# A change to a kernel

A Trainium2 kernel in raw Bass. Each change is traced through the code before it is run; then its result is given, and at the end why.

## The inputs

From the reference program:

~~~python
D_MODEL = 1024
BATCH = 1
SEQ = 256
DEPTH = 1
SB_HEADS = 8
SB_HEAD_DIM = 64
MLA_HEADS = 8
QK_NOPE_DIM = 64
QK_ROPE_DIM = 32
V_HEAD_DIM = 64
Q_LORA_RANK = 256
KV_LORA_RANK = 128
SB_WIDTH = SB_HEADS * SB_HEAD_DIM
MLA_WIDTH = MLA_HEADS * V_HEAD_DIM
D_MIX = SB_WIDTH + MLA_WIDTH
IN_COLS = 3 * SB_WIDTH + Q_LORA_RANK + KV_LORA_RANK + QK_ROPE_DIM
D_FF = 2816
CONV_WIDTH = 3
PLE_DIM = 256
Q_BLOCK = 128
ROPE_THETA = 10000.0
NORM_EPS = 1e-6
MAX_POS_OFFSET = 4096
CHUNK = 64
D_MIX_2 = D_MODEL
C_CONV = D_MIX_2 // 4
CONV_WIDTH_2 = 31
N_HEADS = 8
HEAD_DIM = 64
D_ATT = N_HEADS * HEAD_DIM
D_Q_LAT = 256
D_KV_LAT = 128
IDX_HEADS = 8
IDX_DIM = 64
TOPK_MAX = 256
C_POOL = D_MIX_2 // 4
POOL_WINDOWS = (2, 4, 8, 16)
POOL_GROUP = C_POOL // 4
N_GROUPS = 4
EXPERTS_PER_GROUP = 8
N_EXPERTS = N_GROUPS * EXPERTS_PER_GROUP
D_EXPERT = 512
MOE_BLOCK = 128
EPS = 1e-6
IN_SPLITS = (C_CONV, C_CONV, D_Q_LAT, D_KV_LAT, IDX_HEADS * IDX_DIM, IDX_DIM, IDX_HEADS, C_POOL)
def setup_inputs(seed=0):
    out = dict(first_inputs(seed))
    for name, value in second_inputs(seed + 1).items():
        if name != "x":
            out[name + "_2"] = value
    return out
def setup_inputs(seed=0):
    import zlib
    import numpy as np
    out = dict(_drawn_inputs(seed))
    spreads = {}
    factors = {'conv_b': 6.183,
     'g_ple_gate': 5.526,
     'b_ple_gate': 8.0,
     'norm1_g_2': 8.0,
     'conv_b_2': 52.749,
     'conv_ln_g_2': 8.0,
     'conv_ln_b_2': 50.986,
     'q_norm_g_2': 8.0,
     'kv_norm_g_2': 8.0,
     'w_uq_2': 3.159,
     'w_uk_2': 3.061,
     'pool_scale_2': 5.623,
     'norm2_g_2': 5.33,
     'router_g_b_2': 8.0,
     'router_e_b_2': 8.0}
    for name, (base, spread) in spreads.items():
        noise = np.random.default_rng([zlib.crc32(name.encode()), seed]).standard_normal(out[name].shape)
        drawn = base * np.exp(spread * noise) if base else spread * noise
        out[name] = __import__('jax').numpy.asarray(drawn.astype(out[name].dtype))
    for name, factor in factors.items():
        out[name] = (out[name] * factor).astype(out[name].dtype)
    return out
~~~

## The kernel

This version passes the check below. Parts that the changes do not touch are left out, as marked.

~~~python
import math
import concourse.bass as bass
from concourse import mybir
from contextlib import ExitStack
import numpy as np
F32 = mybir.dt.float32
F32R = mybir.dt.float32r
I32 = mybir.dt.int32
ALU = mybir.AluOpType
ACT = mybir.ActivationFunctionType
AX = mybir.AxisListType
S = 256
NE = 32
RING = 6
SLOT = 4096
# ... lines 16 to 18 left out
OUTSIDE = -3.0e38
# ... lines 20 to 31 left out
CON = {}
NCON = 0
for _n, _c in CONSTS:
    CON[_n] = (NCON, _c)
    NCON += _c
STREAMS = ["win", "wqkv", "wo", "wup", "wdown", "wple", "wgate", "modw", "win2", "wsm2", "wout2", "exps"]
class Queue:
    def __init__(self, sem, serial=False):
        self.sem, self.count, self.items, self.serial = sem, 0, [], serial
    def __call__(self, fn, *waits, inc=1):
        if self.serial and self.count:
            waits += ((self.sem, self.count),)
        self.items.append((waits, fn, self.sem if inc else None, 1))
        self.count += 1 if inc else 0
        return (self.sem, self.count)
    def dma(self, fn, sem, value, *waits):
        self.items.append((waits, fn, sem, 16))
        return (sem, value)
    def emit(self, eng):
        seen = {}
        def wait(w):
# ... lines 53 to 59 left out
            if v > seen.get(id(sem), 0):
                eng.wait_ge(sem, v)
                seen[id(sem)] = v
        for waits, fn, sem, by in self.items:
            for w in waits:
                wait(w)
            ins = fn(eng)
            if sem is not None:
                ins.then_inc(sem, by)
def build(nc, A, out):
    with ExitStack() as ctx:
        def sb(name, shape, dt=F32):
# ... lines 72 to 75 left out
        xT = sb("xT", [128, 2048])
        with nc.sbuf_tensor("fr_h", [128, 2048], F32R) as fr_h:
            pass
        hT = sb("hT", [128, 2048])
        sq = sb("sq", [128, 2048])
        yT = sb("yT", [128, 2048])
        with nc.sbuf_tensor("fr", [128, 17408], F32R) as fr:
            pass
        ar = sb("ar", [128, 17408])
        cols = sb("cols", [128, NCOLS])
        con = sb("con", [128, NCON])
        flag = sb("flag", [128, 1], I32)
        rb = sb("rb", [128, 2, S])
        sd = sb("sd", [128, 2, S])
        misc = sb("misc", [128, 384])
        ps = ctx.enter_context(nc.psum_tensor("ps", [128, 8, 512], F32))
# ... lines 92 to 96 left out
        def load(name, dst, src, *waits):
            return sp.dma(lambda e: e.dma_start(dst, src), sem(f"s_{name}"), 16, *waits)
        def col(name, k=0, n=1):
            o = COL[name][0] + k
            return cols[:, o:o + n]
# ... lines 102 to 104 left out
        def tile(buf, k, o=0):
            return buf[:, o + k * S:o + (k + 1) * S]
        def bank(b, lo=0, hi=512):
            return ps[:, b, lo:hi]
# ... lines 109 to 111 left out
        class Slot:
            def __init__(self, src, n, extra=None):
                if extra is not None:
                    at, name, waits = extra
                    self.i, self.mem = None, ar[:, at:at + n]
                    self.ready = load(name, self.mem, src, waits)
# ... lines 118 to 124 left out
            def ap(self, lo, n):
                return self.mem[:, lo:lo + n]
            def free(self, token):
                if self.i is not None:
                    freed[self.i] = token
        def stream(name, j, n=SLOT, extra=None):
            return Slot(A[name][j][:, 0:n], n, extra)
        read = [None] * 8
        nextb = [0]
        def take():
            b = nextb[0] % 8
            nextb[0] += 1
            return b
        def mm(o, l, r, start, stop, *waits, inc=0):
            return pe(lambda e: e.matmul(o, l, r, start=start, stop=stop, skip_group_check=True), *waits, inc=inc)
        def chain(o, pairs, *waits, first=True):
            n = len(pairs)
            for k, p in enumerate(pairs):
                t = mm(o, p[0], p[1], first and k == 0, k == n - 1, list(waits) if k == 0 else None,
                       p[2] if len(p) > 2 else None, inc=int(k == n - 1))
            return t
        def a_copy(o, i, *w, scale=1.0):
            return act(lambda e: e.activation(o, i, ACT.Copy, scale=scale), *w)
        def a_fn(o, i, f, *w, **kw):
            return act(lambda e: e.activation(o, i, f, **kw), *w)
        def v_copy(o, i, *w):
            return dve(lambda e: e.tensor_copy(o, i), *w)
        def v_tt(o, a, b, op, *w):
            return dve(lambda e: e.tensor_tensor(o, a, b, op), *w)
        def v_ts(o, a, s1, s2, op0, op1, *w):
            if op1 is None:
                return dve(lambda e: e.tensor_scalar(o, a, s1, None, op0), *w)
            return dve(lambda e: e.tensor_scalar(o, a, s1, s2, op0, op1), *w)
        def v_stt(o, a, s, b, op0, op1, *w):
# ... lines 159 to 177 stand in the diff
            return r, dve(lambda e: e.reciprocal(r, sd[:, which, :]), t)
        def apply_norm(dst, src, gain, nt, r, t_r, *waits, at=0):
            out_t = []
            for k in range(nt):
                out_t.append(v_stt(tile(dst, k, at), tile(src, k), gain(k), r, ALU.mult, ALU.mult, t_r, d_cols, *waits))
            return out_t
        class Norm:
# ... lines 185 to 187 left out
            def square(self, i, src, *waits):
                return a_fn(sq[:, i * 512:(i + 1) * 512], src, ACT.Square, self.t if i == 0 else None, *waits)
            def add(self, i, tok):
                for n in range(2):
                    k = 2 * i + n
                    self.t = mm(bank(self.b, 0, S), ones, tile(sq, k), k == 0, k == 7, tok, read[self.b] if k == 0 else None,
                                d_con, inc=int(n == 1))
            def end(self):
# ... lines 196 to 204 stand in the diff
                read[b] = t
# ... lines 206 to 298 stand in the diff
            v = ap.rearrange("p (h n) -> p h n", n=384)
            ts = []
            for h in range(2):
                x = v[:, h, :].rearrange("p (c t) -> p c t", t=128)[:, 0:3:2, :]
                ts.append(pool(lambda e, x=x: e.affine_select(out=x, in_=x, pattern=[[0, 2], [1, 128]], base=-1,
                               channel_multiplier=-1, compare_op=ALU.is_ge, fill=0.0), *w))
            return ts
        OB = (6, 7)
        def weighted(i, src, v, t_src, t_vv, obank):
            for par in range(2):
                h = 2 * i + par
                o = ps[64 * par:64 * par + 64, obank, (i % 2) * S:(i % 2) * S + S]
                mm(o, ar[:, v + 64 * h:v + 64 * h + 64], src[:, par * 384:par * 384 + 256], True, False,
                   t_src, t_vv, read[obank] if i % 2 == 0 else None)
                t = mm(o[:, 128:256], ar[:, v + 512 + 64 * h:v + 512 + 64 * h + 64], src[:, par * 384 + 256:par * 384 + 384],
                       False, True, inc=1)
            return t
        def two(b):
# ... lines 317 to 332 stand in the diff
            t_a = a_fn(a, a, ACT.Exp, t_a, scale=-1.0)
# ... lines 334 to 347 stand in the diff
            wt = pair(wT, i)
# ... lines 349 to 442 stand in the diff
                t1 = dve(lambda e: e.tensor_reduce(m[:, 0:2], s2[:, :, 0:128], AX.X, ALU.max), t, ptok.get(i - 2))
                t2 = dve(lambda e: e.tensor_reduce(m[:, 2:4], s2[:, :, 128:384], AX.X, ALU.max), t)
                t3 = v_ts(m[:, 4:8], m[:, 0:4], -scale, None, ALU.mult, None, t1, t2)
                te = []
# ... lines 447 to 452 left out
                tn = []
                for par in range(2):
                    for lo, hi, c in ((0, 128, par), (128, 384, 2 + par)):
                        x = s[:, par * 384 + lo:par * 384 + hi]
# ... lines 457 to 464 stand in the diff
                        o = ps[:, b + par, n * 128:n * 128 + 128]
# ... lines 466 to 483 stand in the diff
                q, k = qm + S * h, km + S * h
                mm(ps[:, b + par, 0:128], ar[0:96, q:q + 128], ar[0:96, k:k + 128], True, True,
                   t_qm, t_km, t_kmr, read[b], read[b + 1])
# ... lines 487 to 514 stand in the diff
                    b = take()
                    chain(bank(b, 0, S), tiles_of(w, 256 * i, src=src, toks=toks), w.ready, read[b])
# ... lines 517 to 534 stand in the diff
            return low(lo, src, hi.bitcast(F32), ALU.subtract, t)
        wp_n, wp_free = [0], [None] * 4
        def weight_parts(src, low, *waits):
# ... lines 538 to 541 left out
            return i, h, l, split(src, h, l, low, wp_free[i], tx if i >= 2 else None, *waits)
# ... lines 543 to 545 left out
        th = apply_norm(hT, xT, lambda k: col("g_pre_ffn", k), 8, r, t_r)
# ... lines 547 to 551 left out
        def activate(j, bs, t):
            bufs = []
# ... lines 554 to 597 left out
        DB = (4, 5, 6, 7)
        nm, sqd = Norm(0, 0), []
        for j in range(6):
            nk = 4 if j < 5 else 2
            w = stream("wdown", j, nk * 1024)
            for k in range(nk):
                f = 4 * j + k
                fh, fl = tile(fr, f, FH), tile(fr, f, FL)
                for m in range(8):
# ... lines 607 to 615 left out
                    if f == 21 and m % 2 == 1:
                        sqd.append(nm.square(m // 2, bank(DB[m // 2]), t))
            w.free(t)
# ... lines 619 to 625 stand in the diff
        w = stream("wple", 0, 2048)
        nextb[0] = 0
        t_e = []
# ... lines 629 to 636 left out
        nm = Norm(0, 5)
        banks, ts, sqd, tts = [], [], None, []
# ... lines 639 to 656 left out
        r, t_r = nm.end()
        nx, t_x = Norm(1, 6), []
# ... lines 659 to 678 left out
        qu, qabs, vd, score, rel = 3904, 4928, 6976, 8000, 8384
        work, madd = 10432, 10816
        pu, p2, p4, p8, p16, pmx = 11200, 11744, 12288, 12832, 13104, 13376
        sA, wT = 13888, 15424
# ... lines 683 to 685 left out
        th = modulated(1, 0, "norm1_g", r_x)
# ... lines 687 to 693 left out
        read[bg] = tg = a_fn(ar[:, ctmp:ctmp + 512], bank(bg), ACT.Sigmoid, t, t_x)
        upad = ar[:, up:up + 572].rearrange("p (c t) -> p c t", t=286)
        read[bv] = t_u = v_tt(upad[:, :, 30:286], bank(bv).rearrange("p (c t) -> p c t", t=S),
                              ar[:, ctmp:ctmp + 512].rearrange("p (c t) -> p c t", t=S), ALU.mult, tg, t, t_z)
# ... lines 698 to 723 left out
        bq, bk = take(), take()
        chain(bank(bq, 0, S), tiles_of(w, 0), w.ready, read[bq])
        t1 = chain(bank(bq, S, 512), tiles_of(w, 128))
# ... lines 727 to 729 left out
        read[bq] = t1 = a_copy(yT[:, 0:512], bank(bq), t1)
        tk = a_copy(yT[:, 512:768], bank(bk, 0, S), t)
        a_copy(ar[0:64, kiz:kiz + S], ps[0:64, bk, S:512], t, t_z2)
        read[bk] = t_ki = a_copy(ar[64:128, kiz + S:kiz + 512], ps[64:128, bk, S:512], t, t_z2)
# ... lines 734 to 736 left out
        chain(bank(b, 0, S), tiles_of(w, 0, ncol=264), w.ready, read[b])
        t = chain(bank(b, S, 512), tiles_of(w, 128, ncol=264))
        puv = ar[:, pu:pu + 544].rearrange("p (c t) -> p c t", t=272)
        read[b] = t_pu = a_copy(puv[:, :, 16:272], bank(b).rearrange("p (c t) -> p c t", t=S), t, t_z3)
# ... lines 741 to 746 left out
        read[b] = t_wi = a_copy(wi, ps[:, b, 0:16], t)
# ... lines 748 to 750 left out
        t2 = p_tt(pview(p2, 2)[:, :, 16:272], puv[:, :, 16:272], puv[:, :, 15:271], ALU.add, t_pu)
# ... lines 752 to 758 left out
        for lo, src, c in ((0, p2, 0), (64, p4, 0), (0, p8, 1), (64, p16, 1)):
# ... lines 760 to 764 left out
        r, t_r = norm_scale(yT[:, 0:512], 2, 256, 0, t1)
        t_cq = apply_norm(ar, yT, lambda k: col("q_norm", k), 2, r, t_r, at=cqn)
        r, t_r = norm_scale(yT[:, 512:768], 1, 128, 1, tk)
        t_ckv = v_stt(ar[:, ckvn:ckvn + S], yT[:, 512:768], col("kv_norm"), r, ALU.mult, ALU.mult, t_r)
        nextb[0] = 0
# ... lines 770 to 813 left out
        nextb[0] = 0
# ... lines 815 to 829 left out
        t_vd = []
# ... lines 831 to 840 left out
        def dsa_scores(i, b):
# ... lines 842 to 847 left out
        def dsa_mask(i, b, s, t, t_free):
# ... lines 849 to 853 left out
        def conv_norm():
            b = 6
            t = chain(bank(b, 0, S), [(ones, tile(ar, k, cacc)) for k in range(2)], tcv, read[b])
            read[b] = t = a_copy(rb[:, 0, :], bank(b, 0, S), t, t_cq, scale=1.0 / 256)
            tds = [v_tt(tile(ar, c, cacc), tile(ar, c, cacc), rb[:, 0, :], ALU.subtract, t) for c in range(2)]
            r, t_r = norm_scale(ar[:, cacc:cacc + 512], 2, 256, 1, tds, t_ckv)
            tds = [v_tt(tile(ar, c, cacc), tile(ar, c, cacc), r, ALU.mult, t_r) for c in range(2)]
# ... lines 861 to 871 stand in the diff
        for c in range(2):
            t_p = a_fn(tile(yT, 6 + c), bank(b, S * c, S * c + S), ACT.Copy, t, scale=col("pool_scale", c))
        read[b] = t_p
        t_arena = [t, t_at, tcv, t_pm]
        conv_norm()
        nextb[0] = 0
        toks = [t_mix[0], t_mix[1], t_at[0], t_at[0], t_at[1], t_at[1], t_p, t_p]
        banks, ts = project("wout2", yT, toks)
        nx, tt = Norm(1, take()), []
# ... lines 881 to 887 left out
        t_x = tt
        th = modulated(4, 3, "norm2_g", r_x)
        b = take()
        for j in range(2):
            t = chain(ps[:, b, 36 * j:36 * j + 36],
                      [(hT[:, k * S + 128 * j:k * S + 128 * j + 128], rw[:, 36 * k:36 * k + 36], th[k]) for k in range(8)], read[b], t_rw)
# ... lines 894 to 900 stand in the diff
            go += 2 * n
            return o
        go = 80
# ... lines 904 to 908 left out
        def softmax_small(x, n, t):
# ... lines 910 to 914 left out
            t1 = dve(lambda e: e.tensor_reduce(s_[:, :, 0], d, AX.X, ALU.add), t)
            t1 = dve(lambda e: e.reciprocal(s_, s_), t1)
            return d, v_tt(d, d, bc(s_, n), ALU.mult, t1)
        def first_max(p, n, t):
            m, t = rmax(p, t)
            k = alloc(n)
            t1 = v_tt(k, p, bc(m, n), ALU.is_equal, t)
# ... lines 922 to 945 left out
        t1 = v_tt(den, m1, m2, ALU.add, t)
        t1 = dve(lambda e: e.reciprocal(den, den), t1)
        t1 = v_tt(den, den, gmax, ALU.mult, t1)
        msk = alloc(8)
        t_msk = v_tt(msk, oh1, oh2, ALU.add, t)
        t2 = v_tt(oh1, oh1, bc(m1, 8), ALU.mult, t, t_msk)
        t3 = v_tt(oh2, oh2, bc(m2, 8), ALU.mult, t, t_msk)
        t2 = v_tt(oh1, oh1, oh2, ALU.add, t2, t3)
        t2 = v_tt(oh1, oh1, bc(den, 8), ALU.mult, t2, t1)
        G = alloc(32)
# ... lines 956 to 987 left out
        for lo, hi in ((0, 4), (4, 32)):
# ... lines 989 to 995 left out
        read[rk] = t
# ... lines 997 to 1081 left out
        tt = add_experts(t)
# ... lines 1083 to 1085 left out
        def overflow(pe, act, dve, sp):
# ... lines 1087 to 1093 left out
            def omm(o, l, r, start, stop, *waits, inc=0):
                return pe(lambda e: e.matmul(o, l, r, start=start, stop=stop, skip_group_check=True), *waits, inc=inc)
# ... lines 1096 to 1169 left out
        nextb[0] = 0
        r, t_r = norm_scale(xT[:, :], 8, 1024, 0, tt)
        tt = apply_norm(yT, xT, lambda k: col("final_g", k), 8, r, t_r)
# ... lines 1173 to 1194 left out
def _rows(w):
    k, n = w.shape
    return w.reshape(k // 128, 128, n).transpose(1, 0, 2)
# ... lines 1198 to 1203 left out
def lay_out(I):
    L = {k: np.asarray(v) for k, v in I.items()}
# ... lines 1206 to 1208 left out
    A = {}
# ... lines 1210 to 1235 left out
        for half in range(2):
# ... lines 1237 to 1241 left out
    }
    A["con"] = np.concatenate([np.asarray(consts[n_], np.float32) for n_, _ in CONSTS], 1)
    w = L["w_in"]
    kr = w[:, 1920:1952]
# ... lines 1246 to 1255 stand in the diff
    w = L["w_up"]
    A["wup"] = _slots([np.concatenate([w[:, 256 * i:256 * i + 256], w[:, 2816 + 256 * i:2816 + 256 * i + 256]], 1) for i in range(11)])
    A["wdown"] = _slots([L["w_down"][512 * i:512 * i + 512] for i in range(6)])
# ... lines 1259 to 1271 left out
    for g in range(4):
        lo = 64 * (g % 2)
# ... lines 1274 to 1278 left out
    for i, nm in enumerate(("exp_w1_2", "exp_w3_2")):
# ... lines 1280 to 1298 left out
~~~

## The check

Each version is built for the chip and then run in the instruction-level simulator with its race detector on. The run must end, and the outputs must be finite and agree with the reference within bounds. A version can fail by a data race, a semaphore race, a deadlock, NaN or inf, wrong values, a read of memory that it has not written, or a refusal by the build. The simulator fills memory that was never written with NaN and refuses most reads of bytes that still belong to an earlier tile.

## Change 1, to the kernel above

~~~diff
--- before.py
+++ after.py
@@ -159,19 +159,19 @@
             return dve(lambda e: e.scalar_tensor_tensor(out=o, in0=a, scalar=s, in1=b, op0=op0, op1=op1), *w)
         def p_tt(o, a, b, op, *w):
             return pool(lambda e: e.tensor_tensor(o, a, b, op), *w)
-        d_x = load("x", xT[:, :], A["xT"])
         d_cols = load("cols", cols[:, :], A["cols"])
+        d_x = [load(f"x{i}", xT[:, 1024 * i:1024 * i + 1024], A["xT"][:, 1024 * i:1024 * i + 1024]) for i in range(2)]
+        w_q = stream("win", 0)
         d_con = load("con", con[:, :], A["con"])
-        pos_i = sq[:, 1024:1024 + S].bitcast(I32)
+        pos_i = ar[:, 15360:15360 + S].bitcast(I32)
         d_pos = load("pos", pos_i, A["pos"])
         ident, ntri, ones = cn("ident"), cn("ntri"), cn("ones")
         eps = misc[:, 0:1]
         t_eps = dve(lambda e: e.memset(misc[:, 0:1], EPS))
-        t_half = dve(lambda e: e.memset(misc[:, 1:2], 0.0))
-        def norm_scale(src, nt, dim, which, *waits):
-            t = a_fn(sq[:, 0:nt * S], src, ACT.Square, *waits)
-            b = take()
-            t = chain(bank(b, 0, S), [(ones, tile(sq, k)) for k in range(nt)], t, read[b], d_con)
+        def norm_scale(src, nt, dim, which, *waits, at=0, b=None):
+            t = a_fn(sq[:, at:at + nt * S], src, ACT.Square, *waits)
+            b = take() if b is None else b
+            t = chain(bank(b, 0, S), [(ones, tile(sq, k, at)) for k in range(nt)], t, read[b], d_con)
             r = rb[:, which, :]
             t = a_fn(sd[:, which, :], bank(b, 0, S), ACT.Sqrt, t, t_eps, bias=eps, scale=1.0 / dim)
             read[b] = t
@@ -196,9 +196,9 @@
                 r, d = rb[:, self.which, :], sd[:, self.which, :]
                 read[self.b] = t = a_fn(d, bank(self.b, 0, S), ACT.Sqrt, self.t, t_eps, bias=eps, scale=1.0 / 1024)
                 return r, dve(lambda e: e.reciprocal(r, d), t)
-        def residual(src_banks, gain, r, t_r, nb):
+        def residual(src_banks, gain, r, t_r, nb, fill=()):
             nx = Norm(1, nb)
-            out = []
+            out, sqd = [], []
             for i, b in enumerate(src_banks):
                 for n in range(2):
                     t = v_stt(tile(yT, 2 * i + n), bank(b, n * S, n * S + S), gain(2 * i + n), r, ALU.mult, ALU.mult, t_r, d_cols)
@@ -206,93 +206,100 @@
                 o, y = xT[:, i * 512:(i + 1) * 512], yT[:, i * 512:(i + 1) * 512]
                 t = p_tt(o, o, y, ALU.add, t)
                 out.append(t)
-                nx.add(i, nx.square(i, o, t))
+                sqd.append(nx.square(i, o, t))
+            for j in fill:
+                mod_slot(j)
+            for i in range(4):
+                nx.add(i, sqd[i])
             return out, nx.end()
-        qz, kT, vS = 0, 2048, 3072
-        sA, sB, wT = 4096, 5632, 7168
-        qm, km, vm = 8704, 10752, 12800
-        qn, kvn, cosT, sinT, rt = 13824, 14336, 14592, 14848, 15104
+        qT, kT, vS = 0, 1024, 2048
+        sA, sB, wT = 3072, 4608, 6144
+        qm, km, vm = 7680, 9728, 11776
+        qn, kvn, cosT, sinT, rt = 12800, 13312, 13568, 13824, 14080
+        cond, modp, pA, rxo = 15104, 6144, 16384, 17152
         oT = hT
-        t_qz = pool(lambda e: e.memset(ar[:, qz:qz + 2048], 0.0))
-        R = slice(64, 96)
-        pf, kk, an = ar[R, rt:rt + S], ar[R, rt + S:rt + 2 * S], ar[R, rt + 2 * S:rt + 3 * S]
-        t = v_copy(pf, pos_i[R, :], d_pos)
-        t = v_ts(pf, pf, con[R, CON["freq"][0]:CON["freq"][0] + 1], None, ALU.mult, None, t, d_con)
+        def wide(ap, n):
+            return ap.rearrange("p (o t) -> p o t", o=1).broadcast_to([128, n, ap.shape[1]])
+        def by(ap, n):
+            return ap.rearrange("p (n t) -> p n t", t=n)
+        silu_c = misc[:, 8:16]
+        t_silu = a_fn(silu_c, col("c", 0, 8), ACT.Silu, d_cols)
+        t_cond = []
+        def spread_cond(*waits):
+            c = ar[:, cond:cond + 256]
+            t = pool(lambda e: e.memset(c, 0.0), *waits)
+            t_cond.append(pool(lambda e: e.tensor_copy(by(c, 32)[:, :, 0], silu_c), t, t_silu))
+        cm = yT[:, 1536:1920]
+        t = pool(lambda e: e.memset(cm, 0.0))
+        cmv = by(cm, 128)[:, 0:3:2, :]
+        t_cm = pool(lambda e: e.affine_select(out=cmv, in_=cmv, pattern=[[0, 2], [-1, 128]], base=0,
+                    channel_multiplier=1, compare_op=ALU.is_ge, fill=OUTSIDE), t)
+        th = []
+        for k in range(8):
+            th.append(v_ts(tile(hT, k), tile(xT, k), col("g_pre_mix", k), None, ALU.mult, None, d_x[k // 4], d_cols))
+        tsq = [a_fn(sq[:, 1024 * i:1024 * i + 1024], xT[:, 1024 * i:1024 * i + 1024], ACT.Square, d_x[i]) for i in range(2)]
+        def tiles_of(w, m, nt=8, ncol=512, width=128, src=None, toks=None, at=0):
+            src, toks = (hT, th) if src is None else (src, toks)
+            return [(w.ap(k * ncol + m, width), tile(src, k, at), toks[k]) for k in range(nt)]
+        R, R2, RS = slice(64, 96), slice(64, 128), slice(96, 128)
+        pf, kk, an = ar[R2, rt:rt + S], ar[R2, rt + S:rt + 2 * S], ar[R2, rt + 2 * S:rt + 3 * S]
+        t = v_copy(pf, pos_i[R2, :], d_pos)
+        t = v_ts(pf, pf, con[R2, CON["freq"][0]:CON["freq"][0] + 1], None, ALU.mult, None, t, d_con)
         t_ang = t
         C1, C2 = 6.28125, float(np.float32(round((2 * math.pi - 6.28125) * 2 ** 21) / 2 ** 21))
         C3 = 2 * math.pi - C1 - C2
         MAGIC = 12582912.0
-        t_tab = []
+        t_tab, t_an = [], None
         for name, add, dst in (("sin", 0.0, sinT), ("cos", 0.25, cosT)):
+            o = ar[R2, dst:dst + S]
             t = v_ts(kk, pf, 1.0 / (2 * math.pi), add, ALU.mult, ALU.add, t, t_ang)
             t = v_ts(kk, kk, MAGIC, MAGIC, ALU.add, ALU.subtract, t)
-            t = v_stt(an, kk, -C1, pf, ALU.mult, ALU.add, t)
-            t = v_stt(an, kk, -C2, an, ALU.mult, ALU.add, t)
-            t = v_stt(an, kk, -C3, an, ALU.mult, ALU.add, t)
-            t = v_ts(an, an, add * 2 * math.pi, 3.1415925, ALU.add, ALU.min, t)
-            t = v_ts(an, an, -3.1415925, None, ALU.max, None, t)
-            t = a_fn(ar[R, dst:dst + S], an, ACT.Sin, t)
-            if name == "sin":
-                t = v_ts(ar[R, dst:dst + S], ar[R, dst:dst + S], con[R, CON["sign"][0]:CON["sign"][0] + 1], None,
-                         ALU.mult, None, t)
+            t = v_stt(o, kk, -C1, pf, ALU.mult, ALU.add, t)
+            t = v_stt(o, kk, -C2, o, ALU.mult, ALU.add, t)
+            t = v_stt(o, kk, -C3, o, ALU.mult, ALU.add, t)
+            t = v_ts(o, o, add * 2 * math.pi, 3.1415925, ALU.add, ALU.min, t)
+            t = v_ts(o, o, -3.1415925, None, ALU.max, None, t)
             t_tab.append(t)
-        r, t_r = norm_scale(xT[:, :], 8, 1024, 0, d_x)
-        th = apply_norm(hT, xT, lambda k: col("g_pre_mix", k), 8, r, t_r)
-        def tiles_of(w, m, nt=8, ncol=512, width=128, src=None, toks=None, at=0):
-            src, toks = (hT, th) if src is None else (src, toks)
-            return [(w.ap(k * ncol + m, width), tile(src, k, at), toks[k]) for k in range(nt)]
-        w = stream("win", 0)
+        rx0 = ar[:, rxo:rxo + S]
+        b = 0
+        def x_stats():
+            t = chain(bank(0, 0, S), [(ones, tile(sq, k), tsq[k // 4]) for k in range(8)], d_con)
+            read[0] = t = a_fn(sd[:, 0, :], bank(0, 0, S), ACT.Sqrt, t, t_eps, bias=eps, scale=1.0 / 1024)
+            return dve(lambda e: e.reciprocal(rx0, sd[:, 0, :]), t)
+        chain(bank(4, 0, S), tiles_of(w_q, 0), w_q.ready)
+        t1 = chain(bank(4, S, 512), tiles_of(w_q, 128))
+        t_rx = x_stats()
+        chain(bank(5, 0, S), tiles_of(w_q, 256))
+        t2 = chain(bank(5, S, 512), tiles_of(w_q, 384))
+        w_q.free(t2)
         t_q = []
-        for j in range(2):
-            b = take()
-            chain(bank(b, 0, S), tiles_of(w, 256 * j), w.ready, read[b])
-            t = chain(bank(b, S, 512), tiles_of(w, 256 * j + 128))
-            for lo, hi, par in ((0, 64, 0), (64, 128, 1)):
-                dst = ar[lo:hi, qz:qz + 2048].rearrange("p (m e t) -> p m e t", e=2, t=S)[:, 2 * j:2 * j + 2, par, :]
-                src = ps[lo:hi, b, :].rearrange("p (m t) -> p m t", t=S)
-                t2 = a_copy(dst, src, t, t_qz, scale=0.125)
-            read[b] = t2
-            t_q.append(t2)
-        w.free(t)
+        for j, t in enumerate((t1, t2)):
+            o = ar[:, qT + 512 * j:qT + 512 * j + 512]
+            read[4 + j] = v_stt(by(o, S), by(bank(4 + j), S), 0.125, wide(rx0, 2), ALU.mult, ALU.mult, t, t_rx)
+            t_q.append(read[4 + j])
+        for i, dst in enumerate((sinT, cosT)):
+            o = ar[R2, dst:dst + S]
+            t_tab[i] = a_fn(o, o, ACT.Sin, t_tab[i])
+        o = ar[R2, sinT:sinT + S]
+        t_tab[0] = v_ts(o, o, con[R2, CON["sign"][0]:CON["sign"][0] + 1], None, ALU.mult, None, t_tab[0])
+        spread_cond()
+        def soft_tables():
+            act(lambda e: e.preload_act_table_set("natural_log_exp_and_others"), inc=0)
+        soft_tables()
         w = stream("win", 1)
         t_k = []
         for j in range(2):
-            b = take()
-            chain(bank(b, 0, S), tiles_of(w, 256 * j), w.ready, read[b])
+            b = 6 + j
+            chain(bank(b, 0, S), tiles_of(w, 256 * j), w.ready)
             t = chain(bank(b, S, 512), tiles_of(w, 256 * j + 128))
-            read[b] = v_copy(ar[:, kT + 512 * j:kT + 512 * (j + 1)], bank(b), t)
+            o = ar[:, kT + 512 * j:kT + 512 * (j + 1)]
+            read[b] = v_tt(by(o, S), by(bank(b), S), wide(rx0, 2), ALU.mult, t, t_rx)
             t_k.append(read[b])
         w.free(t)
-        w = stream("win", 2)
-        t_v = []
+        rcol = misc[:, 4:6]
         for j in range(2):
-            b = take()
-            t = chain(bank(b), [(hT[:, k * S + 128 * j:k * S + 128 * (j + 1)], w.ap(k * 512, 512), th[k]) for k in range(8)],
-                      w.ready, read[b])
-            read[b] = v_copy(ar[:, vS + 512 * j:vS + 512 * (j + 1)], bank(b), t)
-            t_v.append(read[b])
-        w.free(t)
-        w = stream("win", 3, 8 * 448)
-        bq, bk = take(), take()
-        chain(bank(bq, 0, S), tiles_of(w, 0, ncol=448), w.ready, read[bq])
-        t1 = chain(bank(bq, S, 512), tiles_of(w, 128, ncol=448))
-        chain(bank(bk, 0, S), tiles_of(w, 256, ncol=448), read[bk])
-        bkr = take()
-        chain(ps[R, bkr, 0:S], tiles_of(w, 384, ncol=448, width=32), read[bkr])
-        t2 = chain(ps[R, bkr, S:512], tiles_of(w, 416, ncol=448, width=32))
-        w.free(t2)
-        lat = yT
-        read[bq] = t1 = v_copy(lat[:, 0:512], bank(bq), t1)
-        read[bk] = tk = v_copy(lat[:, 512:768], bank(bk, 0, S), t2)
-        kr = ar[R, rt:rt + S]
-        kr2 = ar[R, rt + S:rt + 2 * S]
-        ta = v_tt(kr, ps[R, bkr, 0:S], ar[R, cosT:cosT + S], ALU.mult, t2, t_tab)
-        tb = v_tt(kr2, ps[R, bkr, S:512], ar[R, sinT:sinT + S], ALU.mult, t2)
-        read[bkr] = tb
-        t_kr = v_tt(kr, kr, kr2, ALU.add, ta, tb)
-        t_kmr = pool(lambda e: e.tensor_copy(
-            ar[R, km:km + 2048].rearrange("p (h t) -> p h t", t=S),
-            ar[R, rt:rt + S].rearrange("p (o t) -> p o t", o=1).broadcast_to([32, 8, S])), t_kr)
+            t = mm(ps[:, 1, j:j + 1], rx0[:, 128 * j:128 * j + 128], ones[:, 0:1], True, True, t_rx, inc=j)
+        read[1] = t_rc = v_ts(rcol, ps[:, 1, 0:2], 1.0 / 128, None, ALU.mult, None, t)
         def pair(buf, i, n=768):
             return ar[:, buf + (i % 2) * 768:buf + (i % 2) * 768 + n]
         def strict(ap, *w):
@@ -317,16 +324,17 @@
             return ps[:, b:b + 2, 0:384]
         def as2(ap):
             return ap.rearrange("p (h n) -> p h n", n=384)
-        z_done, c_done, w_done, pv_done, exp_done = {}, {}, {}, {}, {}
-        t_ob = []
+        z_done, c_done, w_done, pv_done, t_sps = {}, {}, {}, {}, {}
+        nones = misc[:, 128:256]
+        t_no = dve(lambda e: e.memset(misc[:, 128:256], -1.0))
         def sb_scores(i):
             b = 2 * (i % 2)
             for par in range(2):
-                h = 2 * i + par
-                k0 = kT + S * i
-                mm(ps[:, b + par, 0:256], ar[:, k0:k0 + 128], ar[:, qz + S * h:qz + S * h + S], True, True,
+                rows = slice(64 * par, 64 * par + 64)
+                k0, q0 = kT + S * i, qT + S * i
+                mm(ps[:, b + par, 0:256], ar[rows, k0:k0 + 128], ar[rows, q0:q0 + S], True, True,
                    read[b], read[b + 1], t_q, t_k)
-                t = mm(ps[:, b + par, 256:384], ar[:, k0 + 128:k0 + 256], ar[:, qz + S * h + 128:qz + S * h + S],
+                t = mm(ps[:, b + par, 256:384], ar[rows, k0 + 128:k0 + 256], ar[rows, q0 + 128:q0 + S],
                        False, True, inc=1)
             a, l = pair(sA, i), pair(sB, i)
             t_a = a_fn(as2(a), two(b), ACT.Abs, t, z_done.get(i - 2))
@@ -334,14 +342,14 @@
             t_a = a_fn(l, a, ACT.Ln, t_a, c_done.get(i - 2), bias=1.0)
             z_done[i] = t_a
             t_s = v_stt(as2(l), two(b), 0.0, as2(l), ALU.max, ALU.add, t_a)
-            return strict(l, t_s)
-        def sb_weights(i, t_sp):
+            t_sps[i] = [strict(l, t_s), t_no, d_con]
+        def sb_weights(i):
             b = 2 * (i % 2)
             l = pair(sB, i)
             for par in range(2):
                 o = ps[:, b + par, :]
                 x = l[:, par * 384:par * 384 + 384]
-                mm(o[:, 0:256], ntri, x[:, 0:256], False, False, t_sp)
+                mm(o[:, 0:256], ntri, x[:, 0:256], False, False, t_sps[i])
                 mm(o[:, 256:384], ntri, x[:, 256:384], False, False)
                 t = mm(o[:, 128:256], nones, x[:, 256:384], False, True, inc=1)
             c_done[i] = t
@@ -349,94 +357,127 @@
             t = a_fn(as2(wt), two(b), ACT.Exp, t, pv_done.get(i - 2))
             read[b] = read[b + 1] = t
             w_done[i] = strict(wt, t)
-        cond, modp = 16384, 16640
-        t_c0 = pool(lambda e: e.memset(ar[:, cond:cond + 256], 0.0))
-        t_c1 = a_fn(ar[:, cond:cond + 256].rearrange("p (k n) -> p k n", n=32)[:, :, 0], col("c", 0, 8), ACT.Silu, t_c0, d_cols)
+        def sb_values(i):
+            pv_done[i] = weighted(i, pair(wT, i), vS, w_done[i], t_v, OB[i // 2])
         mod = misc[:, 256:304]
-        t_mod = []
+        t_mod, part_of = [], {}
         def mod_slot(j):
             w = stream("modw", j)
-            b, mb = 4, 5
+            b = 4
             for k in range(8):
                 q = 32 * (k % 4)
                 t = mm(ps[q:q + 32, b, :], ar[:, cond + 32 * k:cond + 32 * k + 32], w.ap(k * 512, 512), k < 4, k >= 4,
-                       w.ready, t_c1, read[b], inc=int(k == 7))
+                       w.ready, t_cond[-1], read[b], inc=int(k == 7))
             w.free(t)
-            p = ar[:, modp:modp + 512]
-            read[b] = t = v_copy(p, bank(b), t, t_mod[-2] if len(t_mod) > 1 else None)
+            p = ar[:, modp + 512 * (j % 2):modp + 512 * (j % 2) + 512]
+            read[b] = t = v_copy(p, bank(b), t, part_of.get(j - 2))
+            part_of[j] = t
+            if j:
+                mod_sum(j - 1)
+        def mod_sum(j):
+            p, mb = ar[:, modp + 512 * (j % 2):modp + 512 * (j % 2) + 512], 5
             for i in range(4):
                 t = mm(ps[:, mb, i:i + 1], p[:, 128 * i:128 * i + 128], ones[:, 0:1], True, True,
-                       t, read[mb], inc=int(i == 3))
-            t_mod.append(t)
+                       part_of[j], read[mb], inc=int(i == 3))
+            part_of[j] = t
             read[mb] = t = v_tt(mod[:, 4 * j:4 * j + 4], ps[:, mb, 0:4], col("mod_b", 4 * j, 4), ALU.add, t, d_cols)
             t_mod.append(t)
-        nones = misc[:, 128:256]
-        t_no = dve(lambda e: e.memset(misc[:, 128:256], -1.0))
-        t_sps = {}
-        for i in range(6):
-            if i < 4:
-                t_sps[i] = sb_scores(i)
-            mod_slot(2 * i)
-            if 1 <= i < 5:
-                sb_weights(i - 1, [t_sps[i - 1], t_no, d_con])
-            mod_slot(2 * i + 1)
-            if i >= 2:
-                j = i - 2
-                pv_done[j] = weighted(j, pair(wT, j), vS, w_done[j], t_v, OB[j // 2])
-        t_osb = []
+        sb_scores(0)
+        sb_scores(1)
+        w = stream("win", 3, 8 * 448)
+        bq, bk, bkr = 4, 5, 6
+        chain(bank(bq, 0, S), tiles_of(w, 0, ncol=448), w.ready, read[bq])
+        t1 = chain(bank(bq, S, 512), tiles_of(w, 128, ncol=448))
+        chain(bank(bk, 0, S), tiles_of(w, 256, ncol=448), read[bk])
+        t2 = chain(ps[R2, bkr, 0:S], tiles_of(w, 384, ncol=448, width=64), read[bkr])
+        w.free(t2)
+        lat = yT
+        read[bq] = t1 = v_tt(by(lat[:, 0:512], S), by(bank(bq), S), wide(rx0, 2), ALU.mult, t1, t_rx)
+        read[bk] = tk = v_tt(lat[:, 512:768], bank(bk, 0, S), rx0, ALU.mult, t2)
+        kr = ar[R, rt:rt + S]
+        kr2 = ar[R, rt + S:rt + 2 * S]
+        ta = v_tt(kr, ps[R, bkr, 0:S], ar[R, cosT:cosT + S], ALU.mult, t2, t_tab)
+        tb = v_tt(kr2, ps[RS, bkr, 0:S], ar[RS, sinT:sinT + S], ALU.mult, t2)
+        read[bkr] = tb
+        t_kr = v_tt(kr, kr, kr2, ALU.add, ta, tb)
+        t_kr = v_tt(kr, kr, rx0[R, :], ALU.mult, t_kr)
+        t_kmr = pool(lambda e: e.tensor_copy(
+            ar[R, km:km + 2048].rearrange("p (h t) -> p h t", t=S),
+            ar[R, rt:rt + S].rearrange("p (o t) -> p o t", o=1).broadcast_to([32, 8, S])), t_kr)
+        sb_weights(0)
+        sb_weights(1)
+        w = stream("win", 2)
+        t_v = []
         for j in range(2):
-            read[OB[j]] = a_copy(oT[:, 512 * j:512 * j + 512], bank(OB[j]), pv_done[2 * j + 1])
-            t_osb.append(read[OB[j]])
-        nextb[0] = 0
-        r, t_r = norm_scale(lat[:, 0:512], 2, 256, 0, t1, t_osb)
+            b = 7 - j
+            t = chain(bank(b), [(hT[:, k * S + 128 * j:k * S + 128 * (j + 1)], w.ap(k * 512, 512), th[k]) for k in range(8)],
+                      w.ready, read[b])
+            read[b] = a_copy(ar[:, vS + 512 * j:vS + 512 * (j + 1)], bank(b), t, t_rc, scale=rcol[:, j:j + 1])
+            t_v.append(read[b])
+        w.free(t)
+        r, t_r = norm_scale(lat[:, 0:512], 2, 256, 0, t1, b=4)
+        r2, t_r2 = norm_scale(lat[:, 512:768], 1, 128, 1, tk, b=5, at=1024)
         t_qn = apply_norm(ar, lat, lambda k: col("g_q_lat", k), 2, r, t_r, at=qn)
-        r, t_r = norm_scale(lat[:, 512:768], 1, 128, 1, tk)
-        t_kvn = v_stt(ar[:, kvn:kvn + S], lat[:, 512:768], col("g_kv_lat"), r, ALU.mult, ALU.mult, t_r)
+        t_kvn = v_stt(ar[:, kvn:kvn + S], lat[:, 512:768], col("g_kv_lat"), r2, ALU.mult, ALU.mult, t_r2)
+        soft_tables()
+        sb_scores(2)
+        sb_scores(3)
+        sb_values(0)
+        sb_values(1)
         w = stream("wqkv", 0, 3072)
-        SWP, KVU = 768, 2048
-        t_qm, t_km = [], []
+        KVU = 2048
+        t_qm, t_km, t_osb = [], [], []
+        t_x2 = None
         for i in range(4):
-            b, b2 = take(), take()
+            b = 4 + i % 2
             for par in range(2):
                 h = 2 * i + par
-                chain(ps[0:96, b, par * S:par * S + S],
-                      [(w.ap(k * 1024 + 96 * h, 96), tile(ar, k, qn), t_qn[k]) for k in range(2)], w.ready, read[b])
-                t = chain(ps[R, b2, par * S:par * S + S],
-                          [(w.ap(k * 1024 + SWP + 32 * h, 32), tile(ar, k, qn)) for k in range(2)], read[b2])
+                t = chain(bank(b, par * S, par * S + S),
+                          [(w.ap(k * 1024 + 128 * h, 128), tile(ar, k, qn), t_qn[k]) for k in range(2)], w.ready, read[b])
             q2 = ar[:, qm + 512 * i:qm + 512 * i + 512]
             tq1 = a_copy(q2[0:64, :], ps[0:64, b, :], t)
             x1 = q2[R, :].rearrange("p (h t) -> p h t", t=S)
             o = rt + 2 * S
             x2 = ar[R, o:o + 512].rearrange("p (h t) -> p h t", t=S)
             cb = ar[R, cosT:cosT + S].rearrange("p (o t) -> p o t", o=1).broadcast_to([32, 2, S])
-            sb_ = ar[R, sinT:sinT + S].rearrange("p (o t) -> p o t", o=1).broadcast_to([32, 2, S])
-            ta = v_tt(x1, ps[R, b, :].rearrange("p (h t) -> p h t", t=S), cb, ALU.mult, t, tq1, t_tab)
-            tb = v_tt(x2, ps[R, b2, :].rearrange("p (h t) -> p h t", t=S), sb_, ALU.mult, t,
-                      t_qm[-1] if t_qm else t_kr)
-            read[b], read[b2] = ta, tb
-            t_qm.append(v_tt(x1, x1, x2, ALU.add, ta, tb))
+            sb_ = ar[RS, sinT:sinT + S].rearrange("p (o t) -> p o t", o=1).broadcast_to([32, 2, S])
+            ta = v_tt(x1, ps[R, b, :].rearrange("p (h t) -> p h t", t=S), cb, ALU.mult, t, t_tab)
+            tb = v_tt(x2, ps[RS, b, :].rearrange("p (h t) -> p h t", t=S), sb_, ALU.mult, t, t_x2)
+            read[b] = [tq1, ta, tb]
+            t_x2 = v_tt(x1, x1, x2, ALU.add, ta, tb)
+            t_qm += [tq1, t_x2]
+            if i == 0:
+                read[OB[0]] = a_copy(oT[:, 0:512], bank(OB[0]), pv_done[1])
+                t_osb.append(read[OB[0]])
+            if i == 1:
+                sb_weights(2)
+                sb_weights(3)
         for i in range(4):
-            b = take()
+            b = 4 + i % 2
+            t = chain(bank(b, 0, S), [(w.ap(KVU + 128 * i, 128), ar[:, kvn:kvn + S], t_kvn)], read[b])
             for par in range(2):
-                h = 2 * i + par
-                t = chain(ps[0:64, b, par * S:par * S + S], [(w.ap(KVU + 64 * h, 64), ar[:, kvn:kvn + S], t_kvn)], read[b])
-            read[b] = a_copy(ar[0:64, km + 512 * i:km + 512 * i + 512], ps[0:64, b, :], t)
+                o = ar[0:64, km + 512 * i + S * par:km + 512 * i + S * par + S]
+                read[b] = a_copy(o, ps[64 * par:64 * par + 64, b, 0:S], t)
             t_km.append(read[b])
         t_vm = []
         for j in range(2):
-            b = take()
+            b = 4 + j
             t = chain(bank(b), [(ar[:, kvn + 128 * j:kvn + 128 * j + 128], w.ap(KVU + 512, 512))], read[b])
             read[b] = v_copy(ar[:, vm + 512 * j:vm + 512 * j + 512], bank(b), t)
             t_vm.append(read[b])
         w.free(t)
-        def softmax_heads(score_pair, mask_pair, scale, v, t_vv, bufs, small):
+        sb_values(2)
+        sb_values(3)
+        read[OB[1]] = a_copy(oT[:, 512:1024], bank(OB[1]), pv_done[3])
+        t_osb.append(read[OB[1]])
+        def softmax_heads(score_pair, mask_pair, scale, v, t_vv, bufs, small, fill=None):
             sbuf, pbuf = bufs
             turned, done = {}, {}
             ptok = {}
             def part1(i):
                 b = 2 * (i % 2)
                 t = score_pair(i, b)
-                s = pair(sbuf, i)
+                s = sbuf[i % 2]
                 t = mask_pair(i, b, s, t, turned.get(i - 2))
                 m = small[:, (i % 2) * 16:(i % 2) * 16 + 16]
                 s2 = as2(s)
@@ -457,8 +498,8 @@
                         tn.append(v_ts(x, x, m[:, 12 + c:13 + c], None, ALU.mult, None, t4))
                 ptok[i] = tn
             def part2(i):
-                b = 4
-                s = pair(sbuf, i)
+                b = 2 * (i % 2)
+                s = sbuf[i % 2]
                 for par in range(2):
                     for n, lo in ((0, 0), (1, 128), (2, 256)):
                         x = s[:, par * 384 + lo:par * 384 + lo + 128]
@@ -466,18 +507,20 @@
                         t = pe(lambda e, x=x, o=o: e.transpose(o, x, ident), ptok[i], read[b], read[b + 1],
                                inc=int(par == 1 and n == 2))
                 turned[i] = t
-                p = pair(pbuf, i)
+                p = pbuf[i % 2]
                 read[b] = read[b + 1] = a_copy(as2(p), two(b), t, done.get(i - 2))
-                return read[b]
-            for i in range(6):
-                if i < 4:
-                    part1(i)
-                if 1 <= i < 5:
-                    turned[10 + i - 1] = part2(i - 1)
-                if i >= 2:
-                    j = i - 2
-                    done[j] = weighted(j, pair(pbuf, j), v, turned[10 + j], t_vv, OB[j // 2])
-            return done
+                turned[10 + i] = read[b]
+            def part3(i):
+                done[i] = weighted(i, pbuf[i % 2], v, turned[10 + i], t_vv, OB[i // 2])
+            for step, i in ((1, 0), (1, 1), (0, 0), (2, 0), (0, 1), (1, 2), (3, 0), (0, 2), (2, 1), (0, 3), (1, 3), (3, 1),
+                            (0, 4), (2, 2), (0, 5), (3, 2), (2, 3), (0, 6), (3, 3)):
+                if step:
+                    (part1, part2, part3)[step - 1](i)
+                elif fill:
+                    fill(i)
+                if (step, i) == (3, 1):
+                    yield done[1]
+            yield done[3]
         def mla_scores(i, b):
             for par in range(2):
                 h = 2 * i + par
@@ -487,28 +530,28 @@
                 t = mm(ps[:, b + par, 128:384], ar[0:96, q + 128:q + 256], ar[0:96, k:k + 256], True, True, inc=1)
             return t
         def mla_mask(i, b, s, t, t_free):
-            t = a_copy(as2(s), two(b), t, t_free)
+            t = v_tt(as2(s), two(b), wide(cm, 2), ALU.add, t, t_free, t_cm)
             read[b] = read[b + 1] = t
-            ts = []
-            for par in range(2):
-                x = s[:, par * 384:par * 384 + 384].rearrange("p (c t) -> p c t", t=128)[:, 0:3:2, :]
-                ts.append(pool(lambda e, x=x: e.affine_select(out=x, in_=x, pattern=[[0, 2], [-1, 128]], base=0,
-                               channel_multiplier=1, compare_op=ALU.is_ge, fill=OUTSIDE), t))
-            return ts
+            return t
         small = misc[:, 16:48]
-        done = softmax_heads(mla_scores, mla_mask, 96 ** -0.5, vm, t_vm, (sA, wT), small)
+        tg = []
+        def sb_group():
+            r, t_r = norm_scale(oT[:, 0:1024], 4, 512, 0, t_osb, b=5)
+            soft_tables()
+            tg.extend(apply_norm(hT, hT, lambda k: col("g_grp", k), 4, r, t_r))
+        def mla_fill(i):
+            if i == 1:
+                sb_group()
+            elif i < 6:
+                mod_slot(i - (i > 1))
         t_om = []
-        for j in range(2):
-            read[OB[j]] = a_copy(oT[:, 1024 + 512 * j:1024 + 512 * j + 512], bank(OB[j]), done[2 * j + 1])
-            t_om.append(read[OB[j]])
-        nextb[0] = 0
-        r, t_r = norm_scale(oT[:, 0:1024], 4, 512, 0, t_osb)
-        tg = apply_norm(hT, hT, lambda k: col("g_grp", k), 4, r, t_r)
-        r, t_r = norm_scale(oT[:, 1024:2048], 4, 512, 1, t_om)
-        for k in range(4, 8):
-            tg.append(v_stt(tile(hT, k), tile(hT, k), col("g_grp", k), r, ALU.mult, ALU.mult, t_r))
-        def project(name, src, toks, norm=None):
-            banks, ts, sqd = [], [], None
+        for j, t in enumerate(softmax_heads(mla_scores, mla_mask, 96 ** -0.5, vm, t_vm,
+                              ((yT[:, 0:768], yT[:, 768:1536]), (ar[:, pA:pA + 768], sq[:, 1280:2048])), small, mla_fill)):
+            o = oT[:, 1024 + 512 * j:1536 + 512 * j]
+            read[OB[j]] = a_copy(o, bank(OB[j]), t)
+            t_om.append(a_fn(sq[:, 512 * j:512 * j + 512], o, ACT.Square, read[OB[j]], tg))
+        def project(name, src, toks):
+            banks, ts = [], []
             for j in range(2):
                 w = stream(name, j)
                 for i in range(2):
@@ -517,18 +560,37 @@
                     t = chain(bank(b, S, 512), tiles_of(w, 256 * i + 128, src=src, toks=toks))
                     banks.append(b)
                     ts.append(t)
-                    if norm is not None:
-                        if sqd is not None:
-                            norm.add(2 * j + i - 1, sqd)
-                        sqd = norm.square(2 * j + i, bank(b), t)
                 w.free(t)
-            if norm is not None:
-                norm.add(3, sqd)
             return banks, ts
+        w_o = [stream("wo", j) for j in range(2)]
         nm = Norm(0, 7)
-        banks, ts = project("wo", hT, tg, nm)
+        def wo_half(half, tok, i):
+            w = w_o[i // 2]
+            for n in range(2):
+                for k in range(4 * half, 4 * half + 4):
+                    t = mm(bank(i, n * S, n * S + S), w.ap(k * 512 + 256 * (i % 2) + 128 * n, 128), tile(hT, k),
+                           k == 0 and n == 0, k == 7, w.ready, tok[k], read[i], inc=int(n == 1 and k == 4 * half + 3))
+            return t
+        for i in range(4):
+            wo_half(0, tg, i)
+            if i == 0:
+                t = chain(bank(5, 0, S), [(ones, tile(sq, k), t_om[k // 2]) for k in range(4)], read[5])
+                read[5] = t = a_fn(sd[:, 1, :], bank(5, 0, S), ACT.Sqrt, t, t_eps, bias=eps, scale=1.0 / 512)
+                r = rb[:, 1, :]
+                t_r = dve(lambda e, r=r: e.reciprocal(r, sd[:, 1, :]), t)
+                for k in range(4, 8):
+                    tg.append(v_stt(tile(hT, k), tile(hT, k), col("g_grp", k), r, ALU.mult, ALU.mult, t_r, t_om))
+        banks, sqd = (0, 1, 2, 3), None
+        for i in range(4):
+            t = wo_half(1, tg, i)
+            w_o[i // 2].free(t)
+            if sqd is not None:
+                nm.add(i - 1, sqd)
+            sqd = nm.square(i, bank(i), t, tg)
+        nm.add(3, sqd)
         r, t_r = nm.end()
-        t_x, (r, t_r) = residual(banks, lambda k: col("g_post_mix", k), r, t_r, 6)
+        nextb[0] = 0
+        t_x, (r, t_r) = residual(banks, lambda k: col("g_post_mix", k), r, t_r, 6, fill=(5, 6, 7))
         XH, XL, FH, FL, WP = 0, 2048, 4096, 9728, 15360
         def split(src, hi, lo, low, *waits):
             t = a_copy(hi, src, *waits)
@@ -619,7 +681,9 @@
         for i in range(4):
             nm.add(i, sqd[i])
         r, t_r = nm.end()
-        t_x, (r, t_r) = residual(DB, lambda k: col("g_post_ffn", k), r, t_r, 1)
+        spread_cond(t)
+        t_x, (r, t_r) = residual(DB, lambda k: col("g_post_ffn", k), r, t_r, 1, fill=(8, 9, 10, 11))
+        mod_sum(11)
         th = apply_norm(hT, xT, lambda k: col("g_ple_gate", k), 8, r, t_r)
         pT, eT = 0, 512
         d_p = sp.dma(lambda e: e.dma_start(ar[:, pT:pT + 512], A["pT"]), sem("s_p"), 16, t)
@@ -861,11 +925,12 @@
             for c in range(2):
                 t_mix.append(a_fn(tile(yT, c), tile(ar, c, cacc), ACT.Silu, tds[c], t_cq, t_ckv,
                                   scale=col("ln_g", c), bias=col("ln_b", c)))
-        done = softmax_heads(dsa_scores, dsa_mask, 0.125, vd, t_vd, (sA, wT), small)
         t_at = []
-        for j in range(2):
-            read[OB[j]] = a_copy(yT[:, 512 + 512 * j:1024 + 512 * j], bank(OB[j]), done[2 * j + 1])
+        for j, t in enumerate(softmax_heads(dsa_scores, dsa_mask, 0.125, vd, t_vd,
+                              [[pair(o, i) for i in range(2)] for o in (sA, wT)], small)):
+            read[OB[j]] = a_copy(yT[:, 512 + 512 * j:1024 + 512 * j], bank(OB[j]), t)
             t_at.append(read[OB[j]])
+        t_att = t
         b = take()
         for c in range(2):
             t = chain(bank(b, S * c, S * c + S), [(pw[:, 128 * c:128 * c + 128], tile(ar, c, pmx), t_pm)], t_rw, read[b])
@@ -894,7 +959,7 @@
         go = 0
         lg = ar[:, go:go + 72].rearrange("p (j n) -> p j n", n=36)
         rbias = col("router_b", 0, 36).rearrange("p (o n) -> p o n", o=1).broadcast_to([128, 2, 36])
-        read[b] = t = v_tt(lg, ps[:, b, 0:72].rearrange("p (j n) -> p j n", n=36), rbias, ALU.add, t, done[3], tt)
+        read[b] = t = v_tt(lg, ps[:, b, 0:72].rearrange("p (j n) -> p j n", n=36), rbias, ALU.add, t, t_att, tt)
         def alloc(n):
             nonlocal go
             o = ar[:, go:go + 2 * n].rearrange("p (j n) -> p j n", n=n)
@@ -1246,10 +1311,10 @@
     A["win"] = _slots([w[:, 0:512], w[:, 512:1024], w[:, 1024:1536],
                        np.concatenate([w[:, 1536:1952], kr[:, 16:32], kr[:, 0:16]], 1)])
     q = L["w_q_up"].reshape(256, 8, 96)
-    sw = np.concatenate([q[:, :, 80:96], q[:, :, 64:80]], 2).reshape(256, 256)
+    heads = np.concatenate([q, q[:, :, 80:96], q[:, :, 64:80]], 2).reshape(256, 1024)
     kv = L["w_kv_up"].reshape(128, 8, 128)
     qkv = np.zeros((1, 128, SLOT), np.float32)
-    qkv[0, :, 0:2048] = _rows(np.concatenate([L["w_q_up"], sw], 1)).reshape(128, -1)
+    qkv[0, :, 0:2048] = _rows(heads).reshape(128, -1)
     qkv[0, :, 2048:3072] = np.concatenate([kv[:, :, 0:64].reshape(128, 512), kv[:, :, 64:128].reshape(128, 512)], 1)
     A["wqkv"] = qkv
     A["wo"] = _slots([L["w_o"][:, 0:512], L["w_o"][:, 512:1024]])
~~~

### Trace

1. Hunks in order.
 - Loads: `xT` arrives in two halves, `win` 0 is hoisted, and `pos_i` moves to `ar` 15360:15616. `norm_scale` gains `at` and `b`.
 - `residual` gains `fill`, which issues `mod_slot` calls before the norm matmuls.
 - Arena: `qT` 0, `kT` 1024, `vS` 2048, `sA` 3072, `sB` 4608, `wT` 6144, `qm` 7680, `km` 9728, `vm` 11776, `qn` 12800, `rt` 14080, `cond` 15104, `modp` 6144, `pA` 16384, `rxo` 17152.
 - `hT` holds x times gain, and `rx0` is applied when results are evacuated. RoPE tables are built on partitions 64:128.
 - SB scores use 64-row operands. `mod_slot` is split, with `mod_sum(j-1)` deferred to the next slot.
 - `softmax_heads` becomes a generator with fills, MLA buffers lie in `yT`, `pA` and `sq`, and the mask is an added tile `cm`.
 - `wo` is accumulated in two halves in banks 0 to 3.
 - Modulation slots 5 to 7 move into the first residual and 8 to 11 into the second. DSA iterates the generator. `wqkv` columns are laid out as 128 per head.

2. Front end. `th` waits `d_x[k // 4]`: tile 3 lies in half 0 and tile 4 in half 1. `tsq` squares fill `sq` 0:2048, and `x_stats` waits each half. Banks used are 0 for the statistic, 4 and 5 for q, 6 and 7 for k, and 1 for `rcol`. For `rcol`, `rx0[:, 128 * j:...]` against a ones column sums 128 equal rows and the `1.0 / 128` undoes it. `read[0]` and `read[1]` gate `sb_scores(0)`. The order holds.

3. SB scores read `ar[rows, ...]` with rows 0:64 or 64:128. Could two row tiles write one bank at once? `par` 0 writes bank b and `par` 1 writes b+1, so neighbouring row tiles have different banks. The Trainium skill's PSUM page makes different row tiles in one bank the hazard, and that does not arise here.

4. RoPE: `tb` multiplies `ps[RS, bkr, 0:S]` by `ar[RS, sinT...]`, with 32 lanes starting at 96 in both. One input is PSUM and one SBUF, so the two-SBUF quadrant hazard is absent. Rows 96:128 of `con` for `freq` and `sign` come from lines left out, so their contents stay undecided.

5. MLA score buffers. `yT` 0:768 held `lat`. Its readers are the ACT squares and the norm multiplies giving `t_qn` and `t_kvn`. `mla_scores` waits `t_qm` and `t_km`, whose chains wait those tokens, so the mask write comes later. `cm` at 1536:1920 is disjoint from both 768-wide buffers. Its blocks 0 and 2 carry the triangle and block 1 is zero, matching the score blocks.

6. Probability buffers: `pA` 16384:17152 ends where `rx0` begins. `sq` 1280:2048 misses the latent square at 1024:1280, `sb_group`'s 0:1024 and the `t_om` squares. `nm.square(2)` writes `sq` 1024:1536 only after a `wo_half` token. That token follows `weighted(3)` on PE, where matmuls complete in order.

7. Pair schedule. `part2(0)` transposes into banks 0 and 1 after `read[b]` from the mask. `part1(2)` waits `read[0]` from `part2(0)`'s copy. `part3(1)` precedes `part2(3)`, so `done.get(1)` exists. The first yield gives `done[1]` and the last `done[3]`.

8. `wo_half`: only `k == 0 and n == 0` starts a bank. Its flag clears the bank's written bits. The `n=1, k=0` matmul therefore overwrites columns 256:512, and `half=1` adds to both. The sum is complete at k=7.

9. `mod_slot` runs. `mla_fill` maps i=0 to slot 0, i=1 to `sb_group`, and i=2..5 to slots 1..4. The first residual has `fill=(5, 6, 7)`. At j=0 the part goes to `modp` 6144:6656, the old `wT`. Its copy waits a PE token later than `sb_values(3)`, so the old reads are finished. At j=1 the part goes to 6656:7168, then `mod_sum(0)` reads 6144:6656. At j=2, `part_of.get(0)` is the `mod_sum(0)` matmul token, so reuse is ordered.

10. At j=7 the copy fills `modp + 512 * 1` = 6656:7168. The line `if j: mod_sum(j - 1)` then sums slot 6, not 7. Who sums slot 7? The only calls are this one and the final `mod_sum(11)`. Thus slot 7 is summed inside `mod_slot(8)`, in the second residual's `fill=(8, 9, 10, 11)`, after the whole feed-forward block.

11. Does part 7 survive that block? The constants are `XH, XL, FH, FL, WP = 0, 2048, 4096, 9728, 15360`, on `fr`. `fr` is declared at the same size just before `ar`, and its context closes at once, so `ar` takes the same bytes. Hidden tile f lies at 4096+256f: f=10 is 6656:6912 and f=11 is 6912:7168. These are exactly part 7's bytes. The down loop reads `tile(fr, f, FH)` for f=0..21, so both tiles must have been written there before `DB` is complete.

12. Could part 7 be consumed earlier in lines left out? Those lines are shared with the version before, which has no `mod_sum`. `mod_slot(8)` reads `modp + 512 * (7 % 2)` again at 6656, with no fresh copy.

13. Is it a race first? Slot 7's DVE copy precedes the reciprocal of `nx.end()` in DVE program order. The feed-forward input waits on the DVE tokens after it. The tile 10 and 11 writes feed PE down matmuls, and `mod_sum(7)` follows those on PE. The accesses are ordered, and the bytes are written and finite.

14. Effect, if the read goes through: columns 28:32 of `mod` become sums over 128 hidden features of tiles 10 and 11 plus `mod_b`. `modulated(4, 3, "norm2_g", r_x)` takes groups 4 and 3, and group 3 is columns 24:32. Half of one norm2 modulation vector is then wrong, which reaches the router logits and the experts.

15. Remaining places. The second `spread_cond(t)` writes 15104:15360, which is FL tile 21, and waits the last down matmul. Slot 8's part at 6144:6656 waits later PE work. `d_p` writes 0:512 after the down matmuls. The 128-column head layout in `heads` matches `w.ap(k * 1024 + 128 * h, 128)`, with swapped columns at rows 96:128.

16. Weighing. No ordering fault, illegal operand or unwritten read was found in the printed lines. The lost modulation part is certain on every schedule, ordered and finite. The constant rows in step 4 could only add a second value error. The forecast is finite outputs that miss the reference; the remaining doubt is whether the shifted modulation stays inside the bound.

Verdict before the run: it gives wrong values (chance of passing: 6 in 100).

### Result

The version deadlocked.

~~~text
DeadlockException: Deadlock detected!
simulate(): machine quiescent with 52 timeline(s) still parked — deadlock:
  core 0 I-10813: parked on SemWait { wait: SyncWait { sync_type: semaphore, id: 102, ant_name: Some("s_dve"), wait_mode: sem_ge_imm, wait_value: Some(114), wait_reg: None }, receive_overhead_ns: 4 }
  core 0 I-11947: parked on SemWait { wait: SyncWait { sync_type: semaphore, id: 102, ant_name: Some("s_dve"), wait_mode: sem_ge_imm, wait_value: Some(120), wait_reg: None }, receive_overhead_ns: 8 }
  core 0 I-1510: parked on SemWait { wait: SyncWait { sync_type: semaphore, id: 101, ant_name: Some("s_act"), wait_mode: sem_ge_imm, wait_value: Some(65), wait_reg: None }, receive_overhead_ns: 29 }
  core 0 I-84: parked on SemWait { wait: SyncWait { sync_type: semaphore, id: 100, ant_name: Some("s_pe"), wait_mode: sem_ge_imm, wait_value: Some(93), wait_reg: None }, receive_overhead_ns: 0 }
[cut]
~~~

## Trying a fix

In the cut message `s_act` 65 is the copy of `part2(2)`, which PE needs for `part3(2)`. ACT stands before it: the first `t_om` square, item 64, passes the list `tg` itself. `Queue` stores waits and reads them in `emit`, after `tg.append` has added DVE tokens 114 to 117. The square needs 114, which needs both `t_om` squares. `s_pe` 93 (ring free) and `s_dve` 120 (residual add) lie downstream. Counts past the softmax rest on likely left-out lines. The change's list wait set this off; a snapshot at the call supplies the four intended tokens. The other printed list waits use finished lists. Steps 10 to 12 also hold: `mod_sum(7)` must run before the hidden tiles, and once only.

~~~diff
--- before.py
+++ after.py
@@ -373,5 +373,5 @@
             read[b] = t = v_copy(p, bank(b), t, part_of.get(j - 2))
             part_of[j] = t
-            if j:
+            if j not in (0, 8):
                 mod_sum(j - 1)
         def mod_sum(j):
@@ -550,5 +550,5 @@
             o = oT[:, 1024 + 512 * j:1536 + 512 * j]
             read[OB[j]] = a_copy(o, bank(OB[j]), t)
-            t_om.append(a_fn(sq[:, 512 * j:512 * j + 512], o, ACT.Square, read[OB[j]], tg))
+            t_om.append(a_fn(sq[:, 512 * j:512 * j + 512], o, ACT.Square, read[OB[j]], list(tg)))
         def project(name, src, toks):
             banks, ts = [], []
@@ -592,4 +592,5 @@
         nextb[0] = 0
         t_x, (r, t_r) = residual(banks, lambda k: col("g_post_mix", k), r, t_r, 6, fill=(5, 6, 7))
+        mod_sum(7)
         XH, XL, FH, FL, WP = 0, 2048, 4096, 9728, 15360
         def split(src, hi, lo, low, *waits):
~~~

The snapshot holds only tokens from `sb_group`, enqueued before the first yield, so the cycle is gone and the square still follows the reads of `sq` 0:1024. Slot 7 is summed on PE before the up matmuls, so its bytes are read before tiles 10 and 11 replace them, and `part_of[7]` still gates slot 9. Bank 5 stays guarded by `read[5]`. The remaining risk is left-out code: the constant rows 96:128 and how `modulated` uses `t_mod`. Chance of passing: 83 in 100.

The patched version passed the check.

The run confirms that the three hunks together pass the check (not run on a chip). It tested none alone, so the slot 7 hunks are not proven. "Counts past the softmax rest on likely left-out lines" is too narrow: `s_act` 65 itself needs the exponentials left out of `part1`. The patch cures the cycle and gives up only slot 7's deferred sum. `Queue.__call__` and `dma` still store lists by reference.

## Why change 1 failed

The deciding rule comes from the code and Python's reference semantics: a list given as a wait means what it holds at `emit`. Before the change, no instruction took the whole of `tg` while it could still grow. The second fault's rule: a deferred read must be ordered before the write that reuses its bytes.

A chip would be harmed too (not run): the Trainium skill's page on debugging hangs lists unsatisfiable semaphore waits as a hang cause.

The trace in hindsight. Step 6 went wrong by omission. It used the `t_om` squares only for their `sq` range and never listed their waits, `read[OB[j]], tg`. Step 7 followed the yields without opening the loop body that consumes them. Step 16's "No ordering fault" was thus unsupported. The trace never asked when the queue reads a list given as a wait.

The kernel before the change built `tg` in the same extend-later way. There `norm_scale(oT[:, 1024:2048], 4, 512, 1, t_om)` carried no `tg`, and `tiles_of` took `toks[k]` one at a time.

Steps 10 to 14 name a second fault, modulation slot 7 summed after its bytes are reused. The printed code supports it, but the deadlock comes first, so it was not seen in a run. The patched version no longer has it: slot 7 is summed before the feed-forward block.

To carry over. When a change passes a token list as a wait to a queue that stores waits and emits them later, find every later append to that list and check whether an appended token depends on the instruction that waits, through waits or through the order within a queue.
